# A change to a kernel

A Trainium2 kernel in Tile for eight cores. Each change is traced through the code before it is run; then its result is given, and at the end why.

## The inputs

From the reference program:

~~~python
D_MODEL = 1024
BATCH = 1
SEQ = 512
DEPTH = 1
GRID_W = 64
CTX_LEN = 256
N_HEADS = 6
QK_NOPE_DIM = 128
QK_ROPE_DIM = 64
V_HEAD_DIM = 128
Q_LORA_RANK = 384
KV_LORA_RANK = 256
MLA_WIDTH = N_HEADS * V_HEAD_DIM
FOURIER_GROUPS = 4
FOURIER_GROUP_DIM = 64
FOURIER_WIDTH = FOURIER_GROUPS * FOURIER_GROUP_DIM
MIX_WIDTH = MLA_WIDTH + FOURIER_WIDTH
IN_PROJ_WIDTH = FOURIER_WIDTH + Q_LORA_RANK + KV_LORA_RANK + QK_ROPE_DIM
ROPE_BASE = 10000.0
Q_BLOCK = 128
N_EXPERTS = 32
TOP_K = 4
D_FF = 1024
SWIGLU_LIMIT = 7.0
SWIGLU_ALPHA = 1.702
EXPERT_BLOCK = 128
RMS_EPS = 1e-6
N_MOD = 6
kernel_name = "hybrid_mla_fnet_moe_dit_block"
_drawn_inputs = setup_float32
def setup_float32(seed: int = 0) -> dict:
    key = jax.random.key(0)
    ks = jax.random.split(key, 32)
    f32 = jnp.float32
    L, D = DEPTH, D_MODEL
    def nrm(k, shape, scale):
        return jax.random.normal(k, shape, f32) * scale
    def gain(k, shape):
        return 1.0 + 0.05 * jax.random.normal(k, shape, f32)
    return {
        'x': nrm(ks[0], (BATCH, SEQ, D), 1.0),
        'c': nrm(ks[1], (BATCH, D), 1.0),
        'ctx': nrm(ks[2], (BATCH, CTX_LEN, D), 1.0),
        'c_ctx': nrm(ks[3], (D,), 1.0),
        'w_mod': nrm(ks[4], (L, D, N_MOD * D), 0.5 * D ** -0.5),
        'b_mod': nrm(ks[5], (L, N_MOD * D), 0.01),
        'norm_attn_pre': gain(ks[6], (L, D)),
        'norm_attn_post': gain(ks[7], (L, D)),
        'norm_ffn_pre': gain(ks[8], (L, D)),
        'norm_ffn_post': gain(ks[9], (L, D)),
        'w_in': nrm(ks[10], (L, D, IN_PROJ_WIDTH), D ** -0.5),
        'norm_q_lat': gain(ks[11], (L, Q_LORA_RANK)),
        'norm_kv_lat': gain(ks[12], (L, KV_LORA_RANK)),
        'w_q_up': nrm(ks[13], (L, Q_LORA_RANK, N_HEADS * (QK_NOPE_DIM + QK_ROPE_DIM)), Q_LORA_RANK ** -0.5),
        'w_kv_up': nrm(ks[14], (L, KV_LORA_RANK, N_HEADS * (QK_NOPE_DIM + V_HEAD_DIM)), KV_LORA_RANK ** -0.5),
        'w_fourier': nrm(ks[15], (L, FOURIER_GROUPS, FOURIER_GROUP_DIM, FOURIER_GROUP_DIM), FOURIER_GROUP_DIM ** -0.5),
        'w_out': nrm(ks[16], (L, MIX_WIDTH, D), MIX_WIDTH ** -0.5),
        'w_router': nrm(ks[17], (L, D, N_EXPERTS), D ** -0.5),
        'b_router': nrm(ks[18], (L, N_EXPERTS), 0.01),
        'w_gate': nrm(ks[19], (L, N_EXPERTS, D, D_FF), D ** -0.5),
        'b_gate': nrm(ks[20], (L, N_EXPERTS, D_FF), 0.01),
        'w_up': nrm(ks[21], (L, N_EXPERTS, D, D_FF), D ** -0.5),
        'b_up': nrm(ks[22], (L, N_EXPERTS, D_FF), 0.01),
        'w_down': nrm(ks[23], (L, N_EXPERTS, D_FF, D), D_FF ** -0.5),
        'b_down': nrm(ks[24], (L, N_EXPERTS, D), 0.01),
    }
def setup_float32(seed=0):
    import zlib
    import numpy as np
    out = dict(_drawn_inputs(seed))
    spreads = {}
    factors = {'norm_ffn_post': 3.775,
     'norm_q_lat': 5.328,
     'norm_kv_lat': 4.793,
     'b_router': 3.011,
     'b_gate': 8.0,
     'b_up': 8.0,
     'b_down': 8.0}
    for name, (base, spread) in spreads.items():
        noise = np.random.default_rng([zlib.crc32(name.encode()), seed]).standard_normal(out[name].shape)
        drawn = base * np.exp(spread * noise) if base else spread * noise
        out[name] = __import__('jax').numpy.asarray(drawn.astype(out[name].dtype))
    for name, factor in factors.items():
        out[name] = (out[name] * factor).astype(out[name].dtype)
    return out
def setup_inputs():
    return {k: jnp.asarray(v).astype(jnp.bfloat16) for k, v in setup_float32(0).items()}
~~~

## The kernel

This version passes the check below. Parts that the changes do not touch are left out, as marked.

~~~python
import numpy as np
import ml_dtypes
from concourse import mybir
import concourse.bass as bass
BF = mybir.dt.bfloat16
F32 = mybir.dt.float32
F16 = mybir.dt.float16
AF = mybir.ActivationFunctionType
OP = mybir.AluOpType
AX = mybir.AxisListType
GROUPS = [list(range(8))]
ALL = ("core_a", "core_b", "hbm")
NH = 6
SCALE = float(192 ** -0.5)
def input_shard_spec():
    return {
# ... lines 17 to 20 left out
        "w_gate": (None, ALL, None, None),
        "w_up": (None, ALL, None, None),
        "w_down": (None, ALL, None, None),
# ... lines 24 to 26 left out
def _tables():
    f = np.float32
    n = 512
    row = np.repeat(np.arange(n // 64), 64).astype(np.float64)
    col = np.tile(np.arange(64), n // 64).astype(np.float64)
    inv = 1.0 / (10000.0 ** (np.arange(0, 32, 2, dtype=np.float64) / 32))
    ang = np.concatenate([row[:, None] * inv, col[:, None] * inv], -1)
    rope = np.zeros((8, 96, 64), f)
    rope[:, 64:, :32] = 1.0
    rope[:, :64, :32] = np.cos(ang).reshape(8, 64, 32)
    rope[:, :64, 32:] = np.sin(ang).reshape(8, 64, 32)
    t = np.arange(512)
    th = 2 * np.pi * ((t[:, None] * t[None, :]) % 512) / 512
    s = 1.0 / np.sqrt(512.0 * 64.0)
    cn = (np.cos(th) * s).reshape(8, 64, 8, 64)
    sn = (np.sin(th) * s).reshape(8, 64, 8, 64)
    cs = np.stack([cn, sn], 3)
    cs = cs.transpose(2, 1, 0, 3, 4).reshape(8 * 64, 8 * 128)
    k = np.arange(64)
    tc_ = 2 * np.pi * ((k[:, None] * k[None, :]) % 64) / 64
    bf_blob = np.zeros((128, 512 + 4 * 192), f)
    bf_blob[:, 0:128] = np.eye(128)
    bf_blob[:, 128:256] = np.triu(np.ones((128, 128)), 1)
    for g in range(2):
        bf_blob[g * 64:(g + 1) * 64, 256 + g * 64:256 + (g + 1) * 64] = np.cos(tc_)
        bf_blob[g * 64:(g + 1) * 64, 384 + g * 64:384 + (g + 1) * 64] = -np.sin(tc_)
# ... lines 53 to 55 left out
    f_blob = np.zeros((128, 384), f)
    f_blob[:, :128] = np.eye(128)
    f_blob[:, 128:256] = np.arange(128)[None]
    f_blob[:, 256:384] = np.arange(128)[:, None] % 64 == np.arange(128)[None] % 64
    b16 = ml_dtypes.bfloat16
    return rope.reshape(8 * 96, 64), cs.astype(b16), bf_blob.astype(b16), f_blob
def kernel(tc, ins, outs):
    nc = tc.nc
    V, S, G, T = nc.vector, nc.scalar, nc.gpsimd, nc.tensor
# ... lines 65 to 69 left out
    pid = nc.partition_id()
# ... lines 71 to 77 left out
    def paced(out, in_, lag=2, after=()):
        i = nc.sync.dma_start(out=out, in_=in_)
        if len(chain) >= lag:
            tc.add_manual_dep(i.ins, chain[-lag].ins.name, SYNC, reason="pace")
        for g in after:
            tc.add_manual_dep(i.ins, g.ins.name, SYNC, reason="gate")
        chain.append(i)
    def kview(src):
# ... lines 86 to 100 stand in the diff
        def W(nm, shape, dt):
            return wp.tile(shape, dt, name=nm, tag="W")
        at_cm = ExitStack()
        at_cm.enter_context(tc.manual_schedule(engines={mybir.EngineType.Activation, mybir.EngineType.DVE}))
        at = at_cm.enter_context(tc.tile_pool(name="at", bufs=1))
        pools.append(at_cm.enter_context(tc.psum_pool(name="ps", bufs=1)))
        dma = nc.sync.dma_start
# ... lines 108 to 110 left out
        wmod = [W(f"wmod{i}", [128, 4, 768], BF) for i in range(2)]
        win = [W(f"win{i}", [128, 4, 960], BF) for i in range(2)]
        wo = [W(f"wo{i}", [128, 4, 1024], BF) for i in range(2)]
        kmod = kview(ins["w_mod"][0])
        kin = kview(ins["w_in"][0])
        kwo = kview(ins["w_out"][0])
        dma(out=craw[0:8, :], in_=ins["c"][0].rearrange("(k p) -> k p", p=128))
        dma(out=craw[8:16, :], in_=ins["c_ctx"].rearrange("(k p) -> k p", p=128))
        nc.scalar.dma_start(out=fb[:], in_=fb_d[:, :])
        paced(wmod[0][:], kmod[:, 0:4])
        x96 = at.tile([96, 1024], BF, name="x96", tag="qr3")
        dma(out=x96[:64, :], in_=ins["x"][0])
        dma(out=x96[64:, :], in_=ins["ctx"][0])
        paced(wmod[1][:], kmod[:, 4:8])
        bmod = at.tile([1, 768], BF, name="bmod", tag="qlf")
        nc.gpsimd.dma_start(out=bmod[:], in_=ins["b_mod"][:, :])
        for i, nm in enumerate(["norm_attn_pre", "norm_attn_post", "norm_ffn_pre", "norm_ffn_post"]):
            nc.gpsimd.dma_start(out=graw[i * 8:(i + 1) * 8, :], in_=ins[nm][0].rearrange("(k p) -> k p", p=128))
        def load_win(k, **kw):
            paced(win[k // 4][:, k % 4:k % 4 + 2], kin[:, k:k + 2], **kw)
        load_win(0)
        identf = fb[:, 0:128]
        iota = fb[:, 128:256]
        pairm = fb[:, 256:384]
        zb = cst.tile([128, 512], BF, name="zb")
        V.memset(zb[:], 0.0)
# ... lines 137 to 140 left out
        V.memset(sel10[:, 2:4], 0.0)
        mhalf = cst.tile([128, 1], F32, name="mhalf")
        V.memset(mhalf[:], -0.5)
        warm = cst.tile([1, 1], F32, name="warm")
        S.activation(warm[:], mhalf[0:1, :], AF.Tanh)
        x1 = cst.tile([128, 512], F32, name="x1")
# ... lines 147 to 178 stand in the diff
            cs32 = at.tile([16, 128], F32, name="cs32")
            th = at.tile([16, 128], F32, name="th")
            S.activation(th[:], craw[:], AF.Tanh, scale=0.5)
            V.tensor_scalar(th[:], th[:], 1.0, 0.5, OP.add, OP.mult)
            V.tensor_tensor(cs32[:], th[:], craw[:], OP.mult)
            pt = bank("ptr")
            T.transpose(pt[:, :16], cs32[:], identf[:16, :16])
            sT = at.tile([128, 8, 4], BF, name="sT")
            sv = sT[:].rearrange("p k v -> p v k")
            cv = pt[:, :16].rearrange("p (v k) -> p v k", v=2)
            V.tensor_copy(sv[:, 0:2, :], cv)
            V.tensor_tensor(sv[:, 2:4, :], cv, sv[:, 0:2, :], OP.subtract)
            fill(4)
            junk = at.tile([128, 1024], BF, name="junk")
# ... lines 193 to 199 stand in the diff
                    fill(7)
                    for c in range(6):
                        T.matmul(pm[:, c * 4:c * 4 + 4], bmod[:, c * 128:(c + 1) * 128], sel10[:], start=False, stop=False, skip_group_check=True)
                for k in range(kh * 4, kh * 4 + 4):
# ... lines 204 to 209 stand in the diff
            gather(mall[:], m6[:], "R p f -> S p R f")
            for k in (2, 4, 6):
                load_win(k, after=(m6i,) if k == 2 else ())
            nq = at.tile([64, 384], BF, name="nq")
# ... lines 214 to 252 stand in the diff
            for h in range(2):
                pzv = pz[:, h, :384].rearrange("p (k t) -> p k t", k=4)
                ks = slice(h * 4, h * 4 + 4)
                hT = at.tile([128, 4, 96], F32, name=f"hT{h}", tag=f"oT{h}")
                for v, (a, b) in enumerate(((0, 64), (64, 96))):
                    n = b - a
                    V.tensor_tensor(hT[:, :, a:b], pzv[:, :, a:b], A1[:, v, ks].unsqueeze(2).broadcast_to([128, 4, n]), OP.mult)
                for v, (a, b) in enumerate(((0, 64), (64, 96))):
                    n = b - a
                    V.tensor_tensor(hT[:, :, a:b], hT[:, :, a:b], mv[:, ks, v].unsqueeze(2).broadcast_to([128, 4, n]), OP.add)
                hi = at.tile([128, 4, 96], BF, name=f"hbh{h}", tag=f"qa{h}")
                S.copy(hi[:], hT[:])
                hh.append((hT, hi))
            hb = [[hh[0][1], hh[1][1]], []]
            for h in range(2):
                lo = at.tile([128, 4, 96], BF, name=f"hbl{h}", tag=f"qa{2 + h}")
                V.tensor_tensor(lo[:], hh[h][0][:], hh[h][1][:], OP.subtract)
# ... lines 270 to 280 stand in the diff
            pu = bank("pu")
            for i, (q, k) in enumerate(order[:8]):
                T.matmul(pq[:64, :384], hb[q][k // 4][:, k % 4, :64], win[k // 4][:, k % 4, 256:640], start=(i == 0), stop=False)
            for i, (q, k) in enumerate(order[:8]):
                T.matmul(pk[:96, :320], hb[q][k // 4][:, k % 4, :], win[k // 4][:, k % 4, 640:960], start=(i == 0), stop=False)
            for i, (q, k) in enumerate(order[8:]):
                T.matmul(pq[:64, :384], hb[q][k // 4][:, k % 4, :64], win[k // 4][:, k % 4, 256:640], start=False, stop=(i == 7))
            for i, (q, k) in enumerate(order[8:]):
                T.matmul(pk[:96, :320], hb[q][k // 4][:, k % 4, :], win[k // 4][:, k % 4, 640:960], start=False, stop=(i == 7))
            for k in range(8):
# ... lines 291 to 304 stand in the diff
            t1 = at.tile([96, 2, 32], F32, name="t1")
# ... lines 306 to 324 stand in the diff
            pw = pools[-1].tile([128, 2, 1024], BF, name="pw", tag="s", bufs=2)
            for h in range(NH):
                for l in range(2):
                    o = (h % 4) * 256 + l * 128
                    T.transpose(pw[:, h // 4, o:o + 128], wkv[:, l, h * 256:h * 256 + 128], identb)
            pqt = bankb("pqt")
            for q in range(2):
                for k in range(3):
                    T.transpose(pqt[:, (k * 2 + q) * 64:(k * 2 + q + 1) * 64], qhl[q][:, k * 128:(k + 1) * 128], identb[:64, :64])
# ... lines 334 to 339 stand in the diff
            kts = at.tile([128, 480], BF, name="kts")
            ktsi = V.tensor_copy(kts[:], pkt[:, :480])
            wkT = at.tile([128, 6, 256], BF, name="wkT")
            S.copy(wkT[:, 0:4, :].rearrange("p a f -> p (a f)"), pw[:, 0, :])
            S.copy(wkT[:, 4:6, :].rearrange("p a f -> p (a f)"), pw[:, 1, :512])
            KT = at.tile([128, 8, 5, 96], BF, name="KT")
            VU = at.tile([96, 8, 512], F16, name="VU")
            with tc.collective(replica_groups=GROUPS, shared_outs=[KT[:], VU[:]], sems=2) as cc:
                KTf = KT[:].rearrange("p r a t -> p r (a t)")
                i1 = cc.remote_dma_broadcast_einops(KTf, kts[:], remote_sem=cc.sems[0], repeat="R p f -> S p R f")
                i2 = cc.remote_dma_broadcast_einops(VU[:], vu[:], remote_sem=cc.sems[1], repeat="R p f -> S p R f")
                cc.wait_inc(cc.sems[0], i1, acquire=[KTf])
                cc.wait_inc(cc.sems[1], i2, acquire=[VU[:]])
# ... lines 353 to 358 left out
            paced(cs[:], cs_d[bass.ds(pid * 64, 64), :].rearrange("p (r f) -> p r f", r=8), after=(ktsi,))
            for i in range(2):
                paced(wo[i][:], kwo[:, i * 4:i * 4 + 4])
            for hf in range(2):
                dma(out=x2h[hf * 64:(hf + 1) * 64, :], in_=ins["x"][0, :, hf * 512:(hf + 1) * 512])
            dma(out=wr_b[:], in_=ins["w_router"][0].rearrange("(k p) f -> p k f", p=128))
            dma(out=br_b[:], in_=ins["b_router"][0].partition_broadcast(64))
# ... lines 366 to 379 stand in the diff
                    for q in range(2):
                        T.matmul(pqn[:, h * 64:(h + 1) * 64], wq[:, k, h * 192:h * 192 + 128], qlT[:, k, q, :], start=(k + q == 0), stop=(k == 2 and q == 1))
            qro = pqr[:64, :384].rearrange("p (h i two) -> p two h i", h=6, two=2)
            q1 = at.tile([64, 2, 6, 32], F32, name="q1", tag="Pf", bufs=2)
            q2 = at.tile([64, 2, 6, 32], F32, name="q2", tag="Pf", bufs=2)
            qrf = at.tile([64, 6, 64], F32, name="qrf")
            cq = rope[:64, 0:32].unsqueeze(1).broadcast_to([64, 6, 32])
            sq = rope[:64, 32:64].unsqueeze(1).broadcast_to([64, 6, 32])
            V.tensor_tensor(q1[:, 0], qro[:, 0], cq, OP.mult)
            V.tensor_tensor(q2[:, 1], qro[:, 1], sq, OP.mult)
            V.tensor_tensor(q2[:, 0], qro[:, 0], sq, OP.mult)
            V.tensor_tensor(q1[:, 1], qro[:, 1], cq, OP.mult)
            G.tensor_tensor(qrf[:, :, 0:32], q1[:, 0], q2[:, 1], OP.subtract)
            V.tensor_tensor(qrf[:, :, 32:64], q2[:, 0], q1[:, 1], OP.add)
            qn = [at.tile([128, 384], BF, name=f"qn{q}") for q in range(2)]
            S.copy(qn[0][:], pqn[:, :384])
# ... lines 396 to 398 left out
            S.copy(qr3[:, :, 0, :], qrf[:])
            G.tensor_copy(qr3[:, :, 1, :], qrf[:])
            V.tensor_tensor(qr1[:], qrf[:], qr3[:, :, 0, :], OP.subtract)
            fill(2)
            pqa = [bank("pqa0"), bank("pqa1")]
# ... lines 404 to 407 left out
            pr = pools[-1].tile([128, 2, 1024], BF, name="pr", tag="s", bufs=2)
# ... lines 409 to 414 left out
            S.copy(qa[0][0][:], pqa[0][:, :384])
            S.copy(qa[0][1][:], pqa[1][:, :384])
            V.tensor_tensor(qa[1][0][:], pqa[0][:, :384], qa[0][0][:], OP.subtract)
            G.memset(qrT[64:, 384:], 0.0)
# ... lines 419 to 422 left out
            G.memset(W12[:], 0.0)
            pf = bank("pf")
            for a in range(2):
                for wi in range(2):
                    T.matmul(pf[:, (a * 2 + wi) * 64:(a * 2 + wi + 1) * 64], bfb[:, 256 + wi * 128:384 + wi * 128], wfo[:, a, :], start=True, stop=True)
            pfv = pf[:, :256].rearrange("p (a w d) -> p a w d", a=2, w=2)
            S.copy(W12[:64, :, :, 0:64], pfv[:64])
            S.copy(W12[64:, :, :, 64:128], pfv[64:])
            fill(2)
# ... lines 432 to 439 stand in the diff
                cs_ = slice(c * 128, (c + 1) * 128)
                for hf in range(2):
                    o = sc[:, hf, :384]
                    rr = slice(hf * 4, hf * 4 + 4)
                    prs = []
                    for l in range(2):
# ... lines 446 to 452 left out
            def soft_max(c, sc):
                nm = at.tile([128, 1], F32, name=f"nm{c}")
                V.tensor_reduce(nm[:], sc[:, :, :384], AX.XY, OP.max, negate=True)
                return nm
            def soft_exp(c, sc, nm):
                Pf = at.tile([128, 2, 384], F16, name=f"Pf{c}", tag="Pf", bufs=2)
                sm = at.tile([128, 1], F32, name=f"sm{c}")
                S.activation(Pf[:], sc[:, :, :384], AF.Exp, bias=nm[:], accum_out=sm[:])
                return Pf, sm
            def soft_div(c, sm):
                rs = at.tile([128, 1], F32, name=f"rs{c}")
                V.reciprocal(rs[:], sm[:])
# ... lines 465 to 482 stand in the diff
                pov = bank("pov")
                for hh in range(2):
                    h = c * 2 + hh
                    for l in range(2):
                        T.matmul(pov[:, hh * 64:(hh + 1) * 64], wkv[:, l, h * 256 + 128:h * 256 + 256], olT[c][l][:, hh * 64:(hh + 1) * 64], start=(l == 0), stop=(l == 1))
                V.tensor_copy(oT[c][:, :, 64:128], pov[:, :128].rearrange("p (h t) -> p h t", h=2))
            def mix_of(cc, first, last):
                for i, c in enumerate(cc):
                    for hf in range(2):
                        a = 64 - hf * 64
                        T.matmul(pmx[:], oT[c // 2][:, c % 2, a:a + 128], wo[c // 4][:, c % 4, hf * 512:(hf + 1) * 512],
# ... lines 494 to 496 left out
            P0, m0 = soft_exp(0, sc0, n0)
            sc1 = score(1)
            d0 = soft_div(0, m0)
            n1 = soft_max(1, sc1)
            P1, m1 = soft_exp(1, sc1, n1)
            puc = bank("puc")
            for c in range(2):
                for r in range(8):
# ... lines 505 to 528 stand in the diff
            mix_of((2, 3), False, False)
            pov_of(2)
            mix_of((4, 5), False, True)
# ... lines 532 to 538 stand in the diff
        pools.append(st.enter_context(tc.psum_pool(name="ps2", bufs=1, reuse_waits="tile")))
        pbank = [pools[-1].tile([128, 512], F32, name=f"pb{i}", tag=f"pb{i}", bufs=1) for i in range(6)]
        junk2 = mo.tile([128, 512], BF, name="junk2")
        ss2 = mo.tile([128, 1], F32, name="ss2")
# ... lines 543 to 549 stand in the diff
        h2bi = S.copy(h2b[:], h2[:])
        H = mo.tile([128, 4, 1024], BF, name="H", tag="H")
        with tc.collective(replica_groups=GROUPS, shared_outs=[H[:]], sems=1) as cc:
            (recv,) = cc.sems
            inc = 0
            for hf in range(2):
                inc += cc.remote_dma_broadcast_einops(
                    H[:, :, hf * 512:(hf + 1) * 512], h2b[hf * 64:(hf + 1) * 64, :], remote_sem=recv,
                    repeat="R (j p) f -> S (R p) j f", sizes={"j": 4})
            cc.wait_inc(recv, inc, acquire=[H[:]])
        ph = bank("ph")
# ... lines 561 to 567 stand in the diff
            T.matmul(pl[:64, :32], h2T[:, i, :], wr[:, k, :], start=(i == 0), stop=(i == 7))
        lg = mo.tile([64, 36], F32, name="lg")
        V.memset(lg[:, 32:36], -1e30)
        V.tensor_tensor(lg[:, :32], pl[:64, :32], br_b[:], OP.add)
        m8 = mo.tile([64, 8], F32, name="m8")
        V.max(m8[:], lg[:, :32])
        ng = mo.tile([64, 1], F32, name="ng")
        V.tensor_scalar(ng[:], m8[:, 0:1], -1.0, None, OP.mult)
# ... lines 576 to 578 left out
        ex = mo.tile([64, 32], F32, name="ex")
        S.activation(ex[:], lg[:, :32], AF.Exp, bias=ng[:])
        gt = mo.tile([64, 32], F32, name="gt")
        den = mo.tile([64, 1], F32, name="den")
        V.scalar_tensor_tensor(gt[:], rep[:, :32], -2e38, ex[:], OP.is_le, OP.mult, accum_out=den[:])
        rden = mo.tile([64, 1], F32, name="rden")
# ... lines 585 to 598 stand in the diff
        V.tensor_copy(cm[:, 0], m4[:, 0])
        for j in range(1, 3):
            V.tensor_tensor(cm[:, j], cm[:, j - 1], m4[:, j], OP.add)
        ppos = bank("ppos")
        for j in range(4):
            T.matmul(ppos[:, j * 4:(j + 1) * 4], ltri, m4[:, j], start=True, stop=(j == 0))
# ... lines 605 to 609 left out
        V.scalar_tensor_tensor(pos[:], ppos[:, :16].rearrange("p (j e) -> p j e", j=4), 1.0, m4[:], OP.add, OP.mult)
        V.tensor_scalar(pos[:], pos[:], -1.0, None, OP.add)
# ... lines 612 to 614 left out
        for e in range(4):
# ... lines 616 to 618 left out
            G.tensor_tensor(g_[:], s_[:], g4[:, :, e].unsqueeze(2).broadcast_to([128, 4, 128]), OP.mult)
            Sx.append(s_)
            SGx.append(g_)
        peb = bankb("peb")
        T.transpose(peb[:, :64], eraw[:], identb[:64, :64])
        ebc = mo.tile([128, 2, 4, 8], F32, name="ebc")
        V.tensor_copy(ebc[:, 0].rearrange("p e k -> p (e k)"), peb[:, 0:32])
        V.tensor_scalar(ebc[:, 1].rearrange("p e k -> p (e k)"), peb[:, 32:64], 1.0, None, OP.add)
        pgt = bank("pgt")
        T.transpose(pgt[:32, :64], gn[:], identf[:64, :64])
        V.tensor_copy(gnT[:, 64:128], pgt[:32, :64])
# ... lines 630 to 636 stand in the diff
        def gather_x(e):
            xT = [mo.tile([128, 4, 128], BF, name=f"xT{e}{hf}", tag=f"xT{hf}", bufs=2) for hf in range(2)]
            for hf in range(2):
                px = pxt[hf]
                for kk in range(4):
                    k = hf * 4 + kk
                    for j in range(4):
                        T.matmul(px[:, kk * 128:(kk + 1) * 128].shape_from_register(wreg[e]), H[:, j, k * 128:(k + 1) * 128],
                                 Sx[e][:, j, :].shape_from_register(wreg[e]), start=(j == 0), stop=(j == 3))
                (S.copy if hf else V.tensor_copy)(xT[hf][:].rearrange("p a t -> p (a t)"), px[:])
            return xT
        def gate_up(e, xT, hf, aT):
            for (i, nm) in ((0, "w_gate"), (1, "w_up")):
                w = ew[e][nm][hf]
                for ff in range(4):
                    o = gu[hf][i][:, ff * 128:(ff + 1) * 128].shape_from_register(wreg[e])
                    for k in range(8):
                        T.matmul(o, w[:, k, ff * 128:(ff + 1) * 128], xT[k // 4][:, k % 4, :].shape_from_register(wreg[e]), start=(k == 0), stop=(k == 7))
            pg, pu2 = gu[hf]
            gg = mo.tile([128, 512], F32, name="gg", tag="gg", bufs=2)
            tt = mo.tile([128, 512], F32, name="tt", tag="tt", bufs=2)
            uu = mo.tile([128, 512], F32, name="uu", tag="uu", bufs=2)
            for ff in range(4):
                fs = slice(ff * 128, (ff + 1) * 128)
                V.tensor_scalar(gg[:, fs], pg[:, fs], ebc[:, 0, e, hf * 4 + ff:hf * 4 + ff + 1], 7.0, OP.add, OP.min)
            S.activation(tt[:], gg[:], AF.Tanh, scale=0.851)
            for ff in range(4):
                fs = slice(ff * 128, (ff + 1) * 128)
                S.activation(uu[:, fs], pu2[:, fs], AF.Identity, bias=ebc[:, 1, e, hf * 4 + ff:hf * 4 + ff + 1])
            V.tensor_scalar(uu[:], uu[:], 8.0, -6.0, OP.min, OP.max)
            V.scalar_tensor_tensor(uu[:], uu[:], 0.5, gg[:], OP.mult, OP.mult)
            V.scalar_tensor_tensor(aT[hf][:].rearrange("p a t -> p (a t)"), tt[:], 1.0, uu[:], OP.add, OP.mult)
        def sgt_of(e):
            pst = bankb("pst")
            for j in range(4):
                T.transpose(pst[:, j * 128:(j + 1) * 128], SGx[e][:, j, :], identb)
            sgt = mo.tile([128, 512], BF, name=f"SGT{e}")
            S.copy(sgt[:], pst[:, :512])
            SGT.append(sgt)
        def down(e, aT):
            y = [mo.tile([128, 512], BF, name=f"Y{e}{hf}") for hf in range(2)]
            for hf in range(2):
                py = bank("py")
                for f in range(8):
                    T.matmul(py[:], aT[f // 4][:, f % 4, :], ew[e]["w_down"][hf][:, f, :], start=(f == 0), stop=(f == 7))
                (S.copy if hf else V.tensor_copy)(y[hf][:], py[:])
            Y.append(y)
        part = [[mo.tile([128, 2, 512], BF, name=f"part{hf}{jj}") for jj in range(2)] for hf in range(2)]
        def comb(pc, es, j, hf, first, last):
            for i, e in enumerate(es):
                T.matmul(pc, SGT[e][:, j * 128:(j + 1) * 128], Y[e][hf][:],
# ... lines 688 to 705 stand in the diff
        down(3, aTs[3])
        rcv = [mo.tile([128, 4, 512], BF, name=f"rcv{hf}") for hf in range(2)]
        with tc.collective(replica_groups=GROUPS, shared_outs=[rcv[0][:], rcv[1][:]], sems=2) as cc:
            incs = []
            def send(hf):
                inc = 0
                for j in range(0, 4, 2):
                    inc += cc.remote_dma_broadcast_einops(rcv[hf][:, j:j + 2], part[hf][j // 2][:], remote_sem=cc.sems[hf], rearrange="R (S p) j f -> S (R p) j f")
                incs.append(inc)
# ... lines 715 to 721 left out
            for j in range(2, 4):
                pc = bank("pc")
                comb(pc[:], [0, 1, 2, 3], j, 1, True, True)
            send(1)
            pys = bank("pys")
# ... lines 727 to 730 left out
            for hf in range(2):
                cc.wait_inc(cc.sems[hf], incs[hf], acquire=[rcv[hf][:]])
                a = 64 - hf * 64
                hs = slice(hf * 512, (hf + 1) * 512)
                for j in range(4):
                    T.matmul(pys[:], bfb[:, 512 + j * 192 + a:512 + j * 192 + a + 128], rcv[hf][:, j], start=False, stop=(j == 3 and hf == 1))
# ... lines 737 to 743 stand in the diff
        oall = mo.tile([128, 8, 512], BF, name="oall", tag="p3")
        gather(oall[:], ob[:], "R p f -> S p R f")
        ov = outs[0][0].rearrange("(r p) (h f) -> h p r f", p=64, h=2)
        nc.sync.dma_start(out=ov[0], in_=oall[:64])
        nc.scalar.dma_start(out=ov[1], in_=oall[64:])
~~~

## The check

Each version is built for the chip and then run in the instruction-level simulator with its race detector on. The run must end, and the outputs must be finite and agree with the reference within bounds. A version can fail by a data race, a semaphore race, a deadlock, NaN or inf, wrong values, a read of memory that it has not written, or a refusal by the build. The simulator fills memory that was never written with NaN and refuses most reads of bytes that still belong to an earlier tile. Tile gives a tile its slot at its first write; tiles of one tag take their slots in the order in which the code first writes them, while other ready work may be reordered; a deadlock over slots is found when the kernel is built. The race detector takes semaphore waits and drains, with what follows from them, as order. Queue order serves between TensorE's matmuls and transposes, except in the row-tile case below; on another engine it does not order a compute instruction's write after an earlier compute instruction's read, whatever the distance. It also counts as data races, when nothing orders them, two engines on one PSUM bank and 32-partition quadrant, reads included; two matmuls from different row tiles of one tiling mode into one bank and quadrant; and two Pool instructions in which different Q7 cores both read or both write the same 16 partitions, the cores being counted from each operand's start partition. A wait on an engine's compute instruction covers its earlier compute instructions. Most reads of SBUF or PSUM bytes last written under another tensor's name are refused, padding included.

## Change 1, to the kernel above

~~~diff
--- before.py
+++ after.py
@@ -86,15 +86,16 @@
         return src.rearrange("(k p) f -> p k f", p=128)
     from contextlib import ExitStack
     NW = 13
+    NPRE = 9
     with ExitStack() as st:
         cst = st.enter_context(tc.tile_pool(name="cst", bufs=1))
         wp = st.enter_context(tc.tile_pool(name="wp", bufs=NW))
         dr = st.enter_context(tc.tile_pool(name="dr", bufs=1, space=bass.MemoryType.DRAM))
         pools = []
         def bank(nm):
-            return pools[-1].tile([128, 512], F32, name=nm, tag="b", bufs=3 if len(pools) == 1 else 2)
+            return pools[-1].tile([128, 512], F32, name=nm, tag="b", bufs=4 if len(pools) == 1 else 2)
         def bankb(nm):
-            return pools[-1].tile([128, 1024], BF, name=nm, tag="b", bufs=3 if len(pools) == 1 else 2)
+            return pools[-1].tile([128, 1024], BF, name=nm, tag="b", bufs=4 if len(pools) == 1 else 2)
         def bank2(nm):
             return pools[-1].tile([128, 2, 512], F32, name=nm, tag="s", bufs=2)
         st.enter_context(tc.manual_schedule(engines={mybir.EngineType.PE, mybir.EngineType.SP}))
@@ -147,32 +148,31 @@
         bcr = cst.tile([128, 4, 512], F32, name="bcr")
         gnT = cst.tile([32, 192], BF, name="gnT")
         G.memset(gnT[:], 0.0)
-        scr = pools[-1].tile([128, 512], F32, name="scr", tag="scr", bufs=1)
         def fill(n):
+            fl = bank("fl")
             for _ in range(n):
-                T.matmul(scr[:], zb[:, :128], zb[:], start=True, stop=True)
-        def rstd_of(pool, nm, ssq, n, width, f=1.0):
-            m = pool.tile([n, 1], F32, name=nm + "_m")
-            V.tensor_scalar(m[:], ssq, 1.0 / (width * f * f), 1e-6 / (f * f), OP.mult, OP.add)
-            r = pool.tile([n, 1], F32, name=nm + "_r")
-            G.tensor_tensor(r[:], m[:], mhalf[:n, :], OP.pow)
+                T.matmul(fl[:], zb[:, :128], zb[:], start=True, stop=True)
+        def rnorm(pool, nm, ssq, n, width):
+            r = pool.tile([n, 1], F32, name=nm)
+            G.tensor_scalar(r[:], ssq, 1e-6 * width, -0.5, OP.add, OP.pow)
             return r
-        def rstd_pair(pool, nm, ssq):
+        def rnorm_pair(pool, nm, ssq):
             pp_ = bank(nm + "_p")
             T.matmul(pp_[:, 0:1], pairm, ssq, start=True, stop=True)
-            return rstd_of(pool, nm, pp_[:, 0:1], 128, 1024)
+            m = pool.tile([128, 1], F32, name=nm + "_m")
+            V.tensor_copy(m[:], pp_[:, 0:1])
+            return rnorm(pool, nm, m[:], 128, 1024)
         NM = ("w_gate", "w_up", "w_down")
         ew = [{nm: [None, None] for nm in NM} for e in range(4)]
-        PIECES = [(e, nm, h) for e in range(4) for (nm, h) in (("w_gate", 0), ("w_up", 0), ("w_gate", 1), ("w_up", 1), ("w_down", 0), ("w_down", 1))]
+        UNITS = [(e, nm, h, k) for e in range(4) for (nm, h) in (("w_gate", 0), ("w_up", 0), ("w_gate", 1), ("w_up", 1), ("w_down", 0), ("w_down", 1)) for k in (0, 4)]
         nextp = [0]
-        def load_pieces(n, after=()):
-            for e, nm, h in PIECES[nextp[0]:nextp[0] + n]:
-                t = W(f"{nm}{e}{h}", [128, 8, 512], BF)
-                ew[e][nm][h] = t
+        def load_units(n, after=()):
+            for e, nm, h, k in UNITS[nextp[0]:nextp[0] + n]:
+                if k == 0:
+                    ew[e][nm][h] = W(f"{nm}{e}{h}", [128, 8, 512], BF)
                 v = kview(ins[nm][0, e])[:, :, h * 512:(h + 1) * 512]
-                for k in range(0, 8, 4):
-                    paced(t[:, k:k + 4], v[:, k:k + 4], after=after, lag=3)
-                    after = ()
+                paced(ew[e][nm][h][:, k:k + 4], v[:, k:k + 4], after=after, lag=3)
+                after = ()
             nextp[0] += n
         if True:
             fill(9)
@@ -193,7 +193,7 @@
             junk2a = at.tile([128, 256], BF, name="junk2a")
             ssq = at.tile([96, 1], F32, name="ssq")
             S.activation(junk[:96, :], x96[:], AF.Square, accum_out=ssq[:])
-            r1 = rstd_of(at, "r1", ssq[:], 96, 1024)
+            r1 = rnorm(at, "r1", ssq[:], 96, 1024)
             pm = bank("pm")
             for kh in range(2):
                 if kh:
@@ -204,6 +204,11 @@
                     for c in range(6):
                         T.matmul(pm[:, c * 4:c * 4 + 4], wmod[k // 4][:, k % 4, c * 128:(c + 1) * 128], sT[:, k, :],
                                  start=(k + c == 0), stop=(k == 7), skip_group_check=True)
+            z = at.tile([96, 1024], F32, name="z", tag="PT")
+            V.tensor_scalar(z[:], x96[:], r1[:], 32.0, OP.mult, OP.mult)
+            pz = bank2("pz")
+            for k in range(8):
+                T.transpose(pz[:, k // 4, (k % 4) * 96:(k % 4 + 1) * 96], z[:, k * 128:(k + 1) * 128], identf[:96, :96])
             m6 = at.tile([128, 12], F32, name="m6")
             m6i = V.tensor_reduce(m6[:], pm[:, :24].rearrange("p (c q v) -> p c v q", q=2, v=2), AX.X, OP.add)
             mall = at.tile([128, 8, 12], F32, name="mall")
@@ -214,39 +219,38 @@
             dma(out=nq[:], in_=ins["norm_q_lat"][0].partition_broadcast(64))
             nkv = at.tile([96, 256], BF, name="nkv")
             dma(out=nkv[:], in_=ins["norm_kv_lat"][0].partition_broadcast(96))
+            nqs = at.tile([64, 384], F32, name="nqs")
+            G.tensor_scalar(nqs[:], nq[:], SCALE * float(np.sqrt(384.0)), None, OP.mult)
+            nks = at.tile([96, 256], F32, name="nks")
+            G.tensor_scalar(nks[:], nkv[:], 16.0, None, OP.mult)
             rope = at.tile([96, 64], F32, name="rope")
             dma(out=rope[:], in_=rope_d[bass.ds(pid * 96, 96), :])
             bfb = cst.tile([128, 512 + 768], BF, name="bfb")
             dma(out=bfb[:], in_=bfb_d[:, :])
             identb = bfb[:, 0:128]
             ltri = bfb[:, 128:256]
+            vd = dr.tile([4, 1024], F32, name="vd")
             wkv = at.tile([128, 2, 1536], BF, name="wkv")
-            paced(wkv[:], kview(ins["w_kv_up"][0]))
-            z = at.tile([96, 1024], F32, name="z", tag="PT")
-            V.tensor_scalar(z[:], x96[:], r1[:], None, OP.mult)
             pgr = bank("pgr")
             graf = at.tile([32, 128], F32, name="graf")
             V.tensor_copy(graf[:], graw[:])
             T.transpose(pgr[:, :32], graf[:], identf[:32, :32])
             cols = at.tile([128, 32], F32, name="cols")
             V.tensor_copy(cols[:], pgr[:, :32])
+            cols32 = at.tile([128, 32], F32, name="cols32")
+            V.tensor_scalar(cols32[:], pgr[:, :32], 32.0, None, OP.mult)
             mv = mall[:].rearrange("p r (c v) -> p (r c) v", v=2)
-            fill(5)
-            pz = bank2("pz")
-            for k in range(8):
-                T.transpose(pz[:, k // 4, (k % 4) * 96:(k % 4 + 1) * 96], z[:, k * 128:(k + 1) * 128], identf[:96, :96])
+            fill(8)
             A1 = at.tile([128, 2, 8], F32, name="A1")
             for v in range(2):
                 V.scalar_tensor_tensor(A1[:, v, :], mv[:, 8:16, v], 1.0, cols[:, 0:8], OP.add, OP.mult)
             wq = at.tile([128, 3, 1152], BF, name="wq", tag="PT")
-            paced(wq[:], kview(ins["w_q_up"][0]))
             wfo = at.tile([128, 2, 64], BF, name="wfo")
-            dma(out=wfo[:], in_=ins["w_fourier"][0].rearrange("(a g) c d -> (g c) a d", g=2))
             vc = at.tile([128, 4, 8], F32, name="vc")
-            G.tensor_tensor(vc[:, 0, :], mv[:, 16:24, 0], cols[:, 8:16], OP.mult)
-            V.scalar_tensor_tensor(vc[:, 1, :], mv[:, 32:40, 0], 1.0, cols[:, 16:24], OP.add, OP.mult)
+            G.tensor_tensor(vc[:, 0, :], mv[:, 16:24, 0], cols32[:, 8:16], OP.mult)
+            V.scalar_tensor_tensor(vc[:, 1, :], mv[:, 32:40, 0], 1.0, cols32[:, 16:24], OP.add, OP.mult)
             G.tensor_copy(vc[:, 2, :], mv[:, 24:32, 0])
-            G.tensor_tensor(vc[:, 3, :], mv[:, 40:48, 0], cols[:, 24:32], OP.mult)
+            G.tensor_tensor(vc[:, 3, :], mv[:, 40:48, 0], cols32[:, 24:32], OP.mult)
             pvc = bank("pvc")
             T.transpose(pvc[:32, :128], vc[:].rearrange("p a k -> p (a k)"), identf)
             hh = []
@@ -270,11 +274,10 @@
                 hb[1].append(lo)
             vr = at.tile([32, 128], F32, name="vr")
             V.tensor_copy(vr[:], pvc[:32, :128])
-            vd = dr.tile([4, 1024], F32, name="vd")
+            paced(wkv[:], kview(ins["w_kv_up"][0]))
+            paced(wq[:], kview(ins["w_q_up"][0]))
             dma(out=vd[:].rearrange("a (k p) -> (a k) p", p=128), in_=vr[:])
-            for hf in range(2):
-                dma(out=bcr[hf * 64:(hf + 1) * 64], in_=vd[:, hf * 512:(hf + 1) * 512].partition_broadcast(64))
-            fill(9)
+            dma(out=wfo[:], in_=ins["w_fourier"][0].rearrange("(a g) c d -> (g c) a d", g=2))
             order = [(q, k) for q in range(2) for k in range(8)]
             pq = bank("pq")
             pk = bank("pk")
@@ -291,14 +294,14 @@
                 T.matmul(pu[:64, :256], hb[0][k // 4][:, k % 4, :64], win[k // 4][:, k % 4, 0:256], start=(k == 0), stop=(k == 7))
             ssqq = at.tile([64, 1], F32, name="ssqq")
             S.activation(junk[:64, :384], pq[:64, :384], AF.Square, accum_out=ssqq[:])
-            rq = rstd_of(at, "rq", ssqq[:], 64, 384, SCALE)
+            rq = rnorm(at, "rq", ssqq[:], 64, 384)
             ssk = at.tile([96, 1], F32, name="ssk")
             S.activation(junk2a[:96, :256], pk[:96, :256], AF.Square, accum_out=ssk[:])
             qlf = at.tile([64, 384], F32, name="qlf", tag="qlf")
-            V.scalar_tensor_tensor(qlf[:], pq[:64, :384], rq[:], nq[:], OP.mult, OP.mult)
+            V.scalar_tensor_tensor(qlf[:], pq[:64, :384], rq[:], nqs[:], OP.mult, OP.mult)
             qhl = [at.tile([64, 384], BF, name=f"qhl{q}", tag=f"qhl{q}") for q in range(2)]
             S.copy(qhl[0][:], qlf[:])
-            kvf = at.tile([96, 320], F32, name="kvf")
+            kvf = at.tile([96, 256], F32, name="kvf")
             kro = pk[:96, 256:320].rearrange("p (i two) -> p two i", two=2)
             cosk = rope[:, 0:32].unsqueeze(1).broadcast_to([96, 2, 32])
             sink = rope[:, 32:64].unsqueeze(1).broadcast_to([96, 2, 32])
@@ -306,19 +309,19 @@
             V.tensor_tensor(t1[:], kro, cosk, OP.mult)
             t2 = at.tile([96, 2, 32], F32, name="t2")
             V.tensor_tensor(t2[:], kro, sink, OP.mult)
-            rk = rstd_of(at, "rk", ssk[:], 96, 256)
+            rk = rnorm(at, "rk", ssk[:], 96, 256)
+            V.scalar_tensor_tensor(kvf[:], pk[:96, :256], rk[:], nks[:], OP.mult, OP.mult)
             vu = at.tile([96, 512], F16, name="vu")
-            S.copy(vu[:64, 256:], pu[:64, :256])
             V.tensor_tensor(qhl[1][:], qlf[:], qhl[0][:], OP.subtract)
-            V.scalar_tensor_tensor(kvf[:, :256], pk[:96, :256], rk[:], nkv[:], OP.mult, OP.mult)
             krf = at.tile([96, 64], F32, name="krf")
             G.tensor_tensor(krf[:, 0:32], t1[:, 0, :], t2[:, 1, :], OP.subtract)
             G.tensor_tensor(krf[:, 32:64], t2[:, 0, :], t1[:, 1, :], OP.add)
             kh = at.tile([96, 256], BF, name="kh")
             kl = at.tile([96, 256], BF, name="kl")
             kr2 = at.tile([96, 128], BF, name="kr2")
+            S.copy(kh[:], kvf[:, 0:256])
             S.copy(kr2[:, 0:64], krf[:])
-            S.copy(kh[:], kvf[:, 0:256])
+            S.copy(vu[:64, 256:], pu[:64, :256])
             G.memset(vu[64:, 256:], 0.0)
             G.tensor_tensor(kr2[:, 64:128], krf[:], kr2[:, 0:64], OP.subtract)
             G.tensor_copy(vu[:, :256], kvf[:, :256])
@@ -334,6 +337,11 @@
             qlT = at.tile([128, 3, 2, 64], BF, name="qlT")
             V.tensor_copy(qlT[:].rearrange("p a b t -> p (a b t)"), pqt[:, :384])
             V.tensor_tensor(kl[:], kvf[:, 0:256], kh[:], OP.subtract)
+            pqr = bank("pqr")
+            wqr = wq[:].rearrange("p k (h f) -> p k h f", h=6)
+            for k in range(3):
+                for q in range(2):
+                    T.matmul(pqr[:64, :384], qlT[:, k, q, :], wqr[:, k, :, 128:192], start=(k + q == 0), stop=(k == 2 and q == 1))
             pkt = bankb("pkt")
             for i, src in enumerate((kh[:, 0:128], kh[:, 128:256], kl[:, 0:128], kl[:, 128:256], kr2[:])):
                 T.transpose(pkt[:, i * 96:(i + 1) * 96], src, identb[:96, :96])
@@ -366,14 +374,11 @@
             for i, nm in enumerate(("b_gate", "b_up")):
                 dma(out=eraw[i * 32:(i + 1) * 32, :], in_=ins[nm][0].rearrange("e (k p) -> (e k) p", p=128))
             dma(out=bdn[:], in_=ins["b_down"][0])
-            load_pieces(7)
+            for hf in range(2):
+                dma(out=bcr[hf * 64:(hf + 1) * 64], in_=vd[:, hf * 512:(hf + 1) * 512].partition_broadcast(64))
+            load_units(NPRE)
             wr = cst.tile([128, 8, 32], F32, name="wr")
             G.tensor_copy(wr[:], wr_b[:])
-            pqr = bank("pqr")
-            wqr = wq[:].rearrange("p k (h f) -> p k h f", h=6)
-            for k in range(3):
-                for q in range(2):
-                    T.matmul(pqr[:64, :384], qlT[:, k, q, :], wqr[:, k, :, 128:192], start=(k + q == 0), stop=(k == 2 and q == 1))
             pqn = bank("pqn")
             for h in range(NH):
                 for k in range(3):
@@ -432,8 +437,7 @@
             oT = [at.tile([128, 2, 192], F16, name=f"oT{i}", tag=f"oT{i}") for i in range(4)]
             for o_ in oT:
                 G.memset(o_[:], 0.0)
-            PTp = at.tile([96, 3456], F16, name="PTp", tag="PT")
-            PT = [PTp[:, c * 1024:(c + 1) * 1024].rearrange("p (r t) -> p r t", r=8) for c in range(3)]
+            PT = [[at.tile([96, 4, 128], F16, name=f"PT{c}{hf}") for hf in range(2)] for c in range(3)]
             olT = [[at.tile([128, 128], F16, name=f"olT{c}{l}") for l in range(2)] for c in range(3)]
             def score(c):
                 sc = bank2("sc")
@@ -465,18 +469,22 @@
                 dg = at.tile([128, 128], F16, name=f"dg{c}", tag="dg", bufs=2)
                 V.tensor_scalar(dg[:], identf, rs[:], None, OP.mult)
                 return dg
-            def pt_of(c, Pf, dg):
+            def pt_of(c, Pf, dg, wide):
                 Pv = Pf[:].rearrange("p a (r t) -> p (a r) t", t=96)
-                pp = bank2("pp")
+                if wide:
+                    pp2 = bank2("pp")
+                    pp = [pp2[:, hf, :] for hf in range(2)]
+                else:
+                    pp = [bank(f"pp{hf}") for hf in range(2)]
                 for r in range(8):
-                    T.matmul(pp[:96, r // 4, (r % 4) * 128:(r % 4 + 1) * 128], Pv[:, r, :], dg[:], start=True, stop=True)
-                V.tensor_copy(PT[c][:, 0:4], pp[:96, 0, :].rearrange("p (r f) -> p r f", r=4))
-                S.copy(PT[c][:, 4:8], pp[:96, 1, :].rearrange("p (r f) -> p r f", r=4))
+                    T.matmul(pp[r // 4][:96, (r % 4) * 128:(r % 4 + 1) * 128], Pv[:, r, :], dg[:], start=True, stop=True)
+                V.tensor_copy(PT[c][0][:], pp[0][:96, :].rearrange("p (r f) -> p r f", r=4))
+                S.copy(PT[c][1][:], pp[1][:96, :].rearrange("p (r f) -> p r f", r=4))
             def po_of(c):
                 po = bank("po")
                 for l in range(2):
                     for r in range(8):
-                        T.matmul(po[:, l * 128:(l + 1) * 128], VU[:, r, l * 128:(l + 1) * 128], PT[c][:, r], start=(r == 0), stop=(r == 7))
+                        T.matmul(po[:, l * 128:(l + 1) * 128], VU[:, r, l * 128:(l + 1) * 128], PT[c][r // 4][:, r % 4], start=(r == 0), stop=(r == 7))
                 S.copy(olT[c][0][:], po[:, :128])
                 V.tensor_copy(olT[c][1][:], po[:, 128:256])
             def pov_of(c):
@@ -505,24 +513,24 @@
                     T.matmul(puc[:, c * 128:(c + 1) * 128], VU[:64, r, 256 + c * 128:256 + (c + 1) * 128], cs[:, r, :], start=(r == 0), stop=(r == 7))
             ucs = at.tile([128, 2, 128], BF, name="ucs")
             S.copy(ucs[:].rearrange("p a f -> p (a f)"), puc[:, :256])
+            pt_of(0, P0, d0, False)
             sc2 = score(2)
             d1 = soft_div(1, m1)
             pfo = bank("pfo")
             for a in range(2):
                 T.matmul(pfo[:, a * 64:(a + 1) * 64], W12[:, a, 0, :], ucs[:, a, 0:64], start=True, stop=False)
                 T.matmul(pfo[:, a * 64:(a + 1) * 64], W12[:, a, 1, :], ucs[:, a, 64:128], start=False, stop=True)
+            V.tensor_copy(oT[3][:, :, 64:128], pfo[:, :128].rearrange("p (a t) -> p a t", a=2))
             n2 = soft_max(2, sc2)
-            pt_of(0, P0, d0)
+            pt_of(1, P1, d1, True)
             P2, m2 = soft_exp(2, sc2, n2)
-            V.tensor_copy(oT[3][:, :, 64:128], pfo[:, :128].rearrange("p (a t) -> p a t", a=2))
+            po_of(0)
             pmx = bank("pmx")
             mix_of((6, 7), True, False)
-            po_of(0)
-            pt_of(1, P1, d1)
             d2 = soft_div(2, m2)
             pov_of(0)
             po_of(1)
-            pt_of(2, P2, d2)
+            pt_of(2, P2, d2, True)
             mix_of((0, 1), False, False)
             pov_of(1)
             po_of(2)
@@ -532,7 +540,7 @@
             ssm = at.tile([128, 1], F32, name="ssm")
             S.activation(junk[:, :512], pmx[:], AF.Square, accum_out=ssm[:])
             V.tensor_tensor(x1[:], pmx[:], bcr[:, 0, :], OP.mult)
-            rm = rstd_pair(at, "rm", ssm[:])
+            rm = rnorm_pair(at, "rm", ssm[:])
             V.scalar_tensor_tensor(x1[:], x1[:], rm[:], x2h[:], OP.mult, OP.add)
         at_cm.close()
         mo = st.enter_context(tc.tile_pool(name="mo", bufs=1, reuse_waits="tile"))
@@ -543,7 +551,7 @@
         S.activation(junk2[:], x1[:], AF.Square, accum_out=ss2[:])
         h2p = mo.tile([128, 512], F32, name="h2p", tag="uu", bufs=2)
         V.tensor_tensor(h2p[:], x1[:], bcr[:, 1, :], OP.mult)
-        r2 = rstd_pair(mo, "r2", ss2[:])
+        r2 = rnorm_pair(mo, "r2", ss2[:])
         h2 = mo.tile([128, 512], F32, name="h2", tag="gg", bufs=2)
         V.scalar_tensor_tensor(h2[:], h2p[:], r2[:], bcr[:, 2, :], OP.mult, OP.add)
         h2b = mo.tile([128, 512], BF, name="h2b")
@@ -561,7 +569,8 @@
         for q in range(4):
             T.transpose(ph[:, q * 128:(q + 1) * 128], h2[:, q * 128:(q + 1) * 128], identf)
         h2T = mo.tile([128, 8, 64], F32, name="h2T", tag="tt", bufs=2)
-        V.tensor_copy(h2T[:].rearrange("p k t -> p (k t)"), ph[:])
+        h2Ti = V.tensor_copy(h2T[:].rearrange("p k t -> p (k t)"), ph[:])
+        load_units(1, after=(h2Ti,))
         pl = bank("pl")
         for i in range(8):
             k = (i % 2) * 4 + i // 2
@@ -585,14 +594,13 @@
         V.reciprocal(rden[:], den[:])
         gn = mo.tile([64, 32], F32, name="gn")
         gni = V.tensor_scalar(gn[:], gt[:], rden[:], None, OP.mult)
-        load_pieces(1, after=(h2bi, gni))
-        load_pieces(16)
         GA = mo.tile([128, 4, 32], F32, name="GA")
         gather(GA[:], gn[:], "R (j p) f -> S (R p) j f", {"j": 4})
         for p_ in pbank:
             T.matmul(p_[:], zb[:, :128], zb[:], start=True, stop=True)
         g4 = mo.tile([128, 4, 4], F32, name="g4")
-        V.tensor_copy(g4[:], GA[:, :, bass.ds(pid * 4, 4)])
+        g4i = V.tensor_copy(g4[:], GA[:, :, bass.ds(pid * 4, 4)])
+        load_units(48 - nextp[0], after=(g4i,))
         m4 = mo.tile([128, 4, 4], BF, name="m4")
         V.tensor_scalar(m4[:], g4[:], 0.0, None, OP.is_gt)
         cm = mo.tile([128, 3, 4], BF, name="cm")
@@ -630,7 +638,7 @@
         gu = [pbank[0:2], pbank[2:4]]
         pxt = pbank[4:6]
         wreg = [T.shape_register(e) for e in range(4)]
-        for e in range(4):
+        def width(e):
             n_e = T.value_load(cnt_i[0:1, e:e + 1], min_val=1, max_val=128)
             T.move_shape([wreg[e]], [[(1, n_e)]])
         Y, SGT = [], []
@@ -688,18 +696,24 @@
                          start=(first and i == 0), stop=(last and i == len(es) - 1))
             if last:
                 (S.copy if j % 2 else V.tensor_copy)(part[hf][j // 2][:, j % 2], pc)
-        xT = gather_x(0)
+        width(0)
+        xTs = [gather_x(0)]
+        sgt_of(0)
+        sgt_of(1)
         aTs = []
         for e in range(4):
             aT = [mo.tile([128, 4, 128], BF, name=f"aT{e}{hf}", tag=f"aT{hf}", bufs=2) for hf in range(2)]
-            gate_up(e, xT, 0, aT)
-            sgt_of(e)
+            gate_up(e, xTs[e], 0, aT)
+            if e < 3:
+                width(e + 1)
+                xTs.append(gather_x(e + 1))
             if e:
                 down(e - 1, aTs[-1])
-            gate_up(e, xT, 1, aT)
+            else:
+                sgt_of(2)
+                sgt_of(3)
+            gate_up(e, xTs[e], 1, aT)
             aTs.append(aT)
-            if e < 3:
-                xT = gather_x(e + 1)
         o8 = [p_[:] for p_ in (pxt[0], pxt[1], gu[0][0], gu[0][1], gu[1][0], gu[1][1])]
         for j in range(4):
             comb(o8[j], [0, 1, 2], j, 0, True, False)
@@ -737,7 +751,7 @@
         ssy = mo.tile([128, 1], F32, name="ssy")
         S.activation(junk2[:], pys[:], AF.Square, accum_out=ssy[:])
         of = mo.tile([128, 512], F32, name="of", tag="gg", bufs=2)
-        ry = rstd_pair(mo, "ry", ssy[:])
+        ry = rnorm_pair(mo, "ry", ssy[:])
         V.tensor_tensor(of[:], pys[:], bcr[:, 3, :], OP.mult)
         ob = mo.tile([128, 512], BF, name="ob")
         V.scalar_tensor_tensor(ob[:], of[:], ry[:], x1[:], OP.mult, OP.add)
~~~

### Trace

**Step 1. Hunks in order.**
- `bank`/`bankb` go from 3 to 4 slots of tag "b". `scr` goes, and `fill` takes a "b" tile `fl`.
- `rstd_of` becomes `rnorm`, one Pool `tensor_scalar`; `rstd_pair` becomes `rnorm_pair`.
- `load_pieces` becomes `load_units` (half tiles, tag "W", 13 slots), with `NPRE = 9`.
- `z` and `pz` move up, with a factor 32. New `nqs`, `nks`, `cols32`.
- `vd` is declared earlier; the `wkv`, `wq`, `wfo` loads move down; `bcr` loads later.
- `kvf` shrinks, its write moves, and Activation copies are reordered.
- The `pqr` matmuls move before `pkt`.
- `PT` becomes six own tiles. `pt_of(0)` uses two "b" banks, and attention is reordered.
- Loads are gated on `h2Ti` and `g4i`.
- `width(e)` is called per expert; `gather_x` and `sgt_of` are reordered.

**Step 2. PSUM space.** Before: "b" 3 + "scr" 1 + "s" 2×2 = 8 banks. After: 4 + 4 = 8. In `ps2`, `len(pools)` is 2, so "b" has 2 and `pbank` 6, again 8. It fits.

**Step 3. Can the "b" slots deadlock, with PE, DVE and ACT in code order?** `fl` has no reader, so it frees after its matmuls.
- Early: `ptr` frees at the subtract into `sv`. `pm` frees at `m6i`; the only other tile inside its group is one `fl`. `pgr` frees at `cols32`.
- Middle: `pvc`, `pq`, `pk`, `pu` fill four. `pqt` takes the slot of `pvc`, freed by `vr`. `pqr` can take that of `pq`, freed by `qlf`; `pkt` that of `pk`, freed by `kvf`. All three readers precede on DVE and need no later PE work.
- `kvf` needs `rk`, which needs `ssk` (the second Square on ACT); `qhl[1]` after it needs `qhl[0]`, the ACT copy that follows. No cycle.
- Late: `puc`, `pp0`, `pp1`, `pfo` are four. `puc` frees at `ucs`, the pp pair at their copies, `pfo` at the `oT[3]` copy, then `po`. Afterwards `pmx` is held while `po` and `pov` turn over in three slots, and then `rm_p`.

No PE instruction waits on a slot whose reader needs a later PE instruction.

**Step 4. Tag "s", 2 slots.** Order: `pz`, `pw`, `pr`, `sc0`, `sc1`, `sc2`, pp(1), pp(2). `sc2` needs `sc0` freed by `soft_exp(0)`; pp(1) needs `sc1` freed by `soft_exp(1)`; both exps are issued before. pp(2) comes after `soft_exp(2)` and after the copies of pp(1). On ACT the PT1 copy precedes `P2`, and needs only `P1` and `d1`. `P2` takes the "Pf" slot of `P0`, whose last reader, `pt_of(0)`, is earlier on PE. This closes.

**Step 5. Is the scaling exact?** `r = (ssq + 1e-6·width)^-0.5` is the old rstd divided by sqrt(width).
- `r1`: width 1024, factor 32 in `z`; `A1` keeps the unscaled `cols`.
- `rq`: old f = SCALE gave SCALE·rstd; `nqs` carries `SCALE * float(np.sqrt(384.0))`.
- `rk`: `nks` carries 16 = sqrt(256).
- `rm`, `r2`, `ry`: `bcr` rows 0, 1 and 3 come from `cols32`; row 2, the shift, stays plain.

Each rnorm call has its factor exactly once.

**Step 6. Operand legality.** Pool cannot touch PSUM. `ssq` is SBUF in the single calls; `rnorm_pair` first does `V.tensor_copy(m[:], pp_[:, 0:1])`. `nq`, `nkv`, `cols32` are SBUF. Pow already ran on Pool as `tensor_tensor`; as `tensor_scalar` with two immediates the Trainium skill does not say, so a little doubt stays. `z` mixes a `[96,1]` scalar with 32.0, in the form that `gg` uses with 7.0.

**Step 7. SBUF in bytes.** The `at` pool grows by six PT tiles of 1024, `nqs` 1536, `nks` 1024, `cols32` 128, less 256 for `kvf`: about 8.6 KB.
- `wp`: 13 × 8192 = 106496.
- `cst` printed: fb 1536, zb 1024, x1 2048, bcr 8192, gnT 384, bfb 2560, wr 1024, and inferred wr_b, br_b, x2h, eraw, bdn about 3900, smalls 100: about 20770.
- `at`, large ones: wkv 6144, wq/z 6912, KT 7680, VU 8192, wkT 3072, PT 6144, Pf 3072, oT/hT 4608, qa 3072, cs and junk 4096, x96 2048. These make 55040; the many smaller printed or inferred tiles add about 26800, so about 81850.

The sum is about 209100. The Trainium skill's SBUF page gives about 208 KiB usable, 212992. About 3.9 KB remain. Some declarations are left out, so a refusal for space is possible, but the printed lines do not show it. `mo` starts after `at_cm.close()` and barely changes.

**Step 8. Weight units.** Nine units are pieces 0 to 3 whole and half of piece 4 (k = 0): 5 W tiles, with `wmod`, `win`, `wo` 11 of 13. The next `load_units(1)` is unit 9, piece 4 with k = 4, which reuses `ew[e][nm][h]`. Then 48 − 10 = 38 units start at piece 5 with k = 0. The last is unit 47. No half is missed. Must SP feed anything behind waiting loads? Both later batches wait on `h2Ti` and `g4i`, which need only earlier work; slots free as PE consumes. PE order at e = 1 is pieces 6, 7, then 4, 5, then 8, 9; the spread stays far below 13. This closes.

**Step 9. Moved DMAs.** `wq` reuses the slot of `z`, freed by the `pz` transposes, which are earlier on PE. `pqr` waits for `wq`, which does not wait for the `KT` exchange. `bcr` reads `vd` after its write on a tracked DRAM tile, and is first used at `x1`, much later.

**Step 10. `PT` pieces and `pp`.** `PT[c][r // 4][:, r % 4]` covers r = 0, 3, 4, 7 as (0,0), (0,3), (1,0), (1,3), matching the columns `(r % 4) * 128` of `pp[r // 4]`. DVE and ACT read different banks. All 96 partitions and 512 columns are written before the copies.

**Step 11. `mix_of((6, 7), ...)` after `po_of(0)`.** It reads `oT[3]`, zeroed by the memset and filled from `pfo`. The flag arguments keep their order: first (6,7), last (4,5).

**Step 12. Expert loop.** `width(0)` precedes `gather_x(0)`; `width(e + 1)` precedes `gather_x(e + 1)`. Each expert has its own `wreg[e]`, so changing `wreg[1]` leaves `gate_up(0, ·, 1)` alone. `SGT` is appended 0, 1, then 2, 3 at e = 0, before any `comb`. `xT2` at e = 1 needs the slot of `xT0`, last read by `gate_up(0, xTs[0], 1)`, already issued. `aT2` needs `aT0`, last read by `down(0)` at e = 1. `down(e - 1, aTs[-1])` gets the right tile because the append follows. `pxt` is rewritten only after its tracked copies; columns past the width hold finite data from the `pbank` fill or from an earlier expert.

**Step 13. Forecast.** No fault was found in order, values or slots. The largest doubts are SBUF space (about 3.9 KB of margin by an incomplete sum) and the Pool `tensor_scalar` pow. The riskiest new access is `pqr` holding a "b" bank across `pkt` and the exchange; the earlier `kvf` and `qlf` reads, which free `pk` and `pq`, close it. A pass is expected.

Verdict before the run: it passes the check (chance of passing: 77 in 100).

### Result

The version was refused by the build.

~~~text
AssertionError: tensor_scalar on nc.gpsimd: op0=add and op1=pow must each be one of bypass, add, subtract, mult, max, min, is_equal, is_gt, is_ge, is_le, is_lt, the Pool engine's TENSOR_SCALAR op set (neuron-cc: NCC_IXCG966 "Instruction engine check failed (Pool)"; a bit-vector op pair is a Vector-engine-only form there, NCC_IBIR766). not_equal and the bit-vector ops run on nc.vector.tensor_scalar; divide, pow, mod and abs_max on neither engine's tensor_scalar
~~~

## Trying a fix

The message names a `tensor_scalar` on `nc.gpsimd` with `op0=add` and `op1=pow`; `pow` is outside the Pool set that it lists, and it also rules `divide` and `pow` out of `tensor_scalar` on the Vector engine. The change brought this in with `G.tensor_scalar(r[:], ssq, 1e-6 * width, -0.5, OP.add, OP.pow)` in `rnorm`. Its first call is `r1`; all six norms pass through that line. Step 6 only left a doubt there. The old code raised to the power with Pool `tensor_tensor` and `mhalf`, a form the build accepted. The repair can add the epsilon with a legal single op and raise with that form. Doing both in `r` inside `rnorm` mends every call and keeps the new scaling. The other printed Pool `tensor_scalar` calls, `nqs` and `nks`, use only `mult`.

~~~diff
--- before.py
+++ after.py
@@ -155,5 +155,6 @@
         def rnorm(pool, nm, ssq, n, width):
             r = pool.tile([n, 1], F32, name=nm)
-            G.tensor_scalar(r[:], ssq, 1e-6 * width, -0.5, OP.add, OP.pow)
+            G.tensor_scalar(r[:], ssq, 1e-6 * width, None, OP.add)
+            G.tensor_tensor(r[:], r[:], mhalf[:n, :], OP.pow)
             return r
         def rnorm_pair(pool, nm, ssq):
~~~

`add` alone is in the listed Pool set, and `tensor_tensor` with `pow` and `mhalf` passed before. The result is still (ssq + 1e-6·width)^-0.5. Both operations start at partition 0 and use one element per partition in `r`, so no Q7 core crosses another's partitions, and no tile is added. The refusal came while the code was traced, so it may hide one over SBUF space, with about 3.9 KB of margin by an incomplete sum, or over slots. That is the main remaining risk. Chance of passing: 77 in 100.

The patched version passed the check.

The pass confirms that the power form was the only thing refused, and that neither SBUF space nor the slots hid a second fault for this check; the patched version was not run on a chip. The patch cures the fault. It gives up the single fused Pool instruction, so each norm now has two dependent ones, and it keeps the rest of the change. The add could also run on Vector, as in `rstd_of`.

## Why change 1 failed

The operation set belongs to one instruction form on one engine. `op0` and `op1` of a `tensor_scalar` are each held to that form's set, which the build states in its refusal, so moving the fused line to `V` would have been refused as well. Before the change, `rstd_of` was protected by its split: `V.tensor_scalar` did only `OP.mult, OP.add`, and `mhalf` gave `G.tensor_tensor` its exponent as a tensor.

On a chip. The build refuses this version, so no program exists and nothing reaches a chip.

The trace in hindsight. Step 6 reached the faulty line and let it go with "so a little doubt stays". It took the legality of an operation in one instruction form as weak support for another, then left the question open.

The printed hint lay in the code. The replaced helper already ran a `V.tensor_scalar` with two operations, yet kept `pow` apart and read a tile `mhalf` of -0.5 to supply its exponent. An immediate would have made that read needless, though `warm` reads the tile too.

Step 13 ranked this doubt beside SBUF space, but named the `pqr` bank as the riskiest access. Neither the space doubt of step 7 nor that access came true: the patched version keeps the larger pools and the moved `pqr` matmuls, and it passes. The scaling of step 5 and the unit counts of step 8 recount correctly.

To carry over. When a change fuses operations into one `tensor_scalar`, check each of `op0` and `op1` against the set allowed for that instruction on that engine. `pow` accepted by Pool's `tensor_tensor` says nothing about `tensor_scalar`.
